# A change to a kernel

A Trainium2 kernel in Tile for eight cores. Each change is traced through the code before it is run; then its result is given, and at the end why.

## The inputs

From the reference program:

~~~python
D_MODEL = 1024
BATCH = 1
SEQ = 1024
DEPTH = 1
CHUNK = 64
N_META = 16
Q_BLOCK = 128
EPS = 1e-6
NEG_INF = -1e30
ROPE_BASE = 10000.0
FOX_HEADS = 8
FOX_HEAD_DIM = D_MODEL // (2 * FOX_HEADS)
FOX_WIDTH = FOX_HEADS * FOX_HEAD_DIM
MLA_HEADS = 8
MLA_NOPE_DIM = 64
MLA_ROPE_DIM = 32
MLA_V_DIM = D_MODEL // (2 * MLA_HEADS)
MLA_Q_RANK = D_MODEL // 4
MLA_KV_RANK = D_MODEL // 8
MLA_QK_DIM = MLA_NOPE_DIM + MLA_ROPE_DIM
MLA_WIDTH = MLA_HEADS * MLA_V_DIM
D_MIX = FOX_WIDTH + MLA_WIDTH
IN_SPLITS = (FOX_WIDTH, FOX_WIDTH, FOX_WIDTH, FOX_HEADS, FOX_WIDTH,
             MLA_Q_RANK, MLA_KV_RANK, MLA_ROPE_DIM, MLA_WIDTH)
D_IN = sum(IN_SPLITS)
kernel_name = "hybrid_fox_mla_parallel_heads"
_drawn_inputs = setup_float32
def setup_float32(seed: int = 0) -> dict:
    key = jax.random.key(0)
    ks = jax.random.split(key, 14)
    n = jax.random.normal
    f32 = jnp.float32
    return {
        "x": n(ks[0], (BATCH, SEQ, D_MODEL), f32),
        "meta": n(ks[1], (N_META, D_MODEL), f32),
        "norm_pre": 1.0 + 0.05 * n(ks[2], (DEPTH, D_MODEL), f32),
        "norm_post": 1.0 + 0.05 * n(ks[3], (DEPTH, D_MODEL), f32),
        "w_in": n(ks[4], (DEPTH, D_MODEL, D_IN), f32) * D_MODEL ** -0.5,
        "b_f": 2.0 + 0.5 * n(ks[5], (DEPTH, FOX_HEADS), f32),
        "q_norm": 1.0 + 0.05 * n(ks[6], (DEPTH, MLA_Q_RANK), f32),
        "w_uq": n(ks[7], (DEPTH, MLA_Q_RANK, MLA_HEADS * MLA_QK_DIM), f32) * MLA_Q_RANK ** -0.5,
        "kv_norm": 1.0 + 0.05 * n(ks[8], (DEPTH, MLA_KV_RANK), f32),
        "w_ukv": n(ks[9], (DEPTH, MLA_KV_RANK, MLA_HEADS * (MLA_NOPE_DIM + MLA_V_DIM)), f32) * MLA_KV_RANK ** -0.5,
        "w_out": n(ks[10], (DEPTH, D_MIX, D_MODEL), f32) * D_MIX ** -0.5,
    }
def setup_float32(seed=0):
    import zlib
    import numpy as np
    out = dict(_drawn_inputs(seed))
    spreads = {}
    factors = {'q_norm': 5.054, 'kv_norm': 3.14}
    for name, (base, spread) in spreads.items():
        noise = np.random.default_rng([zlib.crc32(name.encode()), seed]).standard_normal(out[name].shape)
        drawn = base * np.exp(spread * noise) if base else spread * noise
        out[name] = __import__('jax').numpy.asarray(drawn.astype(out[name].dtype))
    for name, factor in factors.items():
        out[name] = (out[name] * factor).astype(out[name].dtype)
    return out
def setup_inputs():
    return {k: jnp.asarray(v).astype(jnp.bfloat16) for k, v in setup_float32(0).items()}
~~~

## The kernel

This version passes the check below.

~~~python
import numpy as np
import ml_dtypes
from concourse import mybir
import concourse.bass as bass
from concourse.masks import make_identity
from concourse.libnrt import PhysicalAddress
from concourse import replica_groups as rgs
BF = mybir.dt.bfloat16
F32 = mybir.dt.float32
A = mybir.AluOpType
AF = mybir.ActivationFunctionType
X = mybir.AxisListType.X
PSUM = bass.MemoryType.PSUM
NEG = -1e30
EPS = 1e-6
def input_shard_spec():
    return {}
def _consts():
    p = np.arange(128)
    bf = ml_dtypes.bfloat16
    triS = np.where(p[None, :] > p[:, None], NEG, 0.0)
    triT = triS.T
    mlaS = np.where((p[None, :] >= 64) & (p[:, None] < 64), NEG, 0.0)
    mlaT = mlaS.T
    upper = (p[:, None] <= p[None, :])
    group = ((p[:, None] % 32) == (p[None, :] % 32))
    metacol = (p < 16)[:, None]
    cb = np.concatenate([triS, triT, mlaS, mlaT, upper, group, metacol], axis=1).astype(bf)
    pos = np.concatenate([np.arange(1024) + 16, np.minimum(p, 15)]).astype(np.float32)
    inv = np.float32(10000.0) ** (-np.arange(0, 32, 2, dtype=np.float32) / np.float32(32))
    ang = pos[:, None] * inv[None, :].astype(np.float32)
    rope = np.concatenate([np.cos(ang), np.sin(ang)], axis=1).astype(np.float32)
    return cb, rope
def kernel(tc, ins, outs):
    nc = tc.nc
    cb_np, rope_np = _consts()
    ALL = [list(range(8))]
    x = ins["x"][0]
    w_in = ins["w_in"][0].rearrange("(k p) c -> p k c", p=128)
    nc.scalar.preload_act_table_set("natural_log_exp_and_others")
    with tc.tile_pool(name="sb", bufs=1) as pool, \
            tc.tile_pool(name="rot", bufs=3) as rot, \
            tc.tile_pool(name="pp", bufs=1, space=PSUM) as pp, \
            tc.manual_schedule():
        def bank(tag, bufs, dt=F32, n=512):
            return pp.tile([128, n], dt, name=tag, tag=tag, bufs=bufs)
        def col(ap, n):
            return ap.rearrange("p (k o) -> p k o", o=1).broadcast_to([128, ap.shape[1], n])
        junkw = pool.tile([128, 512], BF, name="junkw")
        nc.vector.memset(junkw[:].bitcast(F32), 0.0)
        xT = pool.tile([128, 8, 1024], BF, name="xT")
        xTm = pool.tile([128, 8, 128], BF, name="xTm")
        g8 = pool.tile([8, 128], BF, name="g8")
        nc.sync.dma_start(out=g8[:], in_=ins["norm_pre"][0].rearrange("(k p) -> k p", p=128))
        def load_x(t0, t1):
            nc.sync.dma_start_transpose(out=xT[:, :, 128 * t0:128 * t1], in_=x[128 * t0:128 * t1, :])
        load_x(0, 1)
        ident_t = pool.tile([128, 128], BF, name="ident")
        make_identity(nc, ident_t[:])
        ident = ident_t[:]
        apid = nc.scalar.partition_id()
        dpid = nc.vector.partition_id()
        gpid = nc.gpsimd.partition_id()
        wqk_raw = pool.tile([128, 8, 128], BF, name="wqk_raw")
        wn_raw = pool.tile([128, 8, 193], BF, name="wn_raw")
        def load_w(eng, i, dst, off, n=64):
            eng.dma_start(out=dst, in_=w_in[:, :, bass.ds(i * n + off, n)])
        load_w(nc.scalar, apid, wqk_raw[:, :, 0:64], 0)
        load_w(nc.scalar, apid, wqk_raw[:, :, 64:128], 512)
        load_w(nc.scalar, apid, wn_raw[:, :, 0:64], 1024)
        load_x(1, 2)
        pid = nc.sync.partition_id()
        load_w(nc.gpsimd, gpid, wn_raw[:, :, 64:65], 1536, 1)
        load_x(2, 3)
        load_x(3, 4)
        nc.vector.memset(xTm[:].bitcast(F32), 0.0)
        nc.sync.dma_start_transpose(out=xTm[:, :, 0:16], in_=ins["meta"][:, :])
        load_x(4, 6)
        load_x(6, 8)
        wlat = pool.tile([128, 8, 416], BF, name="wlat")
        nc.sync.dma_start(out=wlat[:], in_=w_in[:, :, 2056:2472])
        cb_d = nc.inline_tensor(cb_np)
        cb = pool.tile([128, 769], BF, name="cb")
        nc.sync.dma_start(out=cb[:], in_=cb_d[:, :])
        triS, triT, mlaS, mlaT = (cb[:, 128 * n:128 * n + 128] for n in range(4))
        bfb = pool.tile([128, 1], BF, name="bfb")
        nc.sync.dma_start(out=bfb[:], in_=ins["b_f"][0:1, bass.ds(pid, 1)].partition_broadcast(128))
        norms = pool.tile([128, 3], BF, name="norms")
        nc.sync.dma_start(out=norms[:, 0:2], in_=ins["q_norm"][0].rearrange("(k p) -> p k", p=128))
        nc.sync.dma_start(out=norms[:, 2:3], in_=ins["kv_norm"][0].rearrange("(k p) -> p k", p=128))
        rope_d = nc.inline_tensor(rope_np)
        rope_own = pool.tile([128, 32], F32, name="rope_own")
        nc.sync.dma_start(out=rope_own[:], in_=rope_d[bass.ds(pid * 128, 128), :])
        rope_meta = pool.tile([128, 32], F32, name="rope_meta")
        nc.sync.dma_start(out=rope_meta[:], in_=rope_d[1024:1152, :])
        load_w(nc.sync, pid, wn_raw[:, :, 65:129], 1544)
        load_w(nc.sync, pid, wn_raw[:, :, 129:193], 2472)
        wuq = pool.tile([128, 2, 768], BF, name="wuq")
        nc.sync.dma_start(out=wuq[:], in_=ins["w_uq"][0].rearrange("(k p) c -> p k c", p=128))
        wukv = pool.tile([128, 1024], BF, name="wukv")
        nc.sync.dma_start(out=wukv[:], in_=ins["w_ukv"][0])
        wukv_own = pool.tile([128, 128], BF, name="wukv_own")
        nc.sync.dma_start(out=wukv_own[:], in_=ins["w_ukv"][0][:, bass.ds(pid * 128, 128)])
        wout = pool.tile([128, 8, 1024], BF, name="wout")
        gpost = pool.tile([128, 256], BF, name="gpost")
        xres = pool.tile([128, 4, 256], BF, name="xres")
        def late_loads():
            for n in range(2):
                nc.sync.dma_start(out=wout[64 * n:64 * n + 64, :, :],
                                  in_=ins["w_out"][0][512 * n:512 * n + 512, :].rearrange("(r p) c -> p r c", p=64))
            xv = x.rearrange("(q t) d -> t q d", q=4)
            for g in range(4):
                nc.sync.dma_start(out=gpost[32 * g:32 * g + 32, :],
                                  in_=ins["norm_post"][0, 256 * g:256 * g + 256].partition_broadcast(32))
                nc.sync.dma_start(out=xres[32 * g:32 * g + 32, :, :],
                                  in_=xv[bass.ds(pid * 32, 32), :, 256 * g:256 * g + 256])
        eps = pool.tile([128, 1], F32, name="eps")
        nc.vector.memset(eps[:], EPS)
        onec = pool.tile([128, 1], BF, name="onec")
        nc.vector.memset(onec[:], 1.0)
        one32 = pool.tile([128, 1], F32, name="one32")
        nc.vector.memset(one32[:], 1.0)
        ones9 = pool.tile([128, 9], F32, name="ones9")
        nc.vector.memset(ones9[:], 1.0)
        gps0 = pp.tile([128, 8], BF, name="gps0", tag="C", bufs=1)
        nc.tensor.transpose(gps0[:], g8[:], ident_t[0:8, 0:8])
        gpre = pool.tile([128, 8], BF, name="gpre")
        nc.vector.tensor_copy(gpre[:], gps0[:])
        metaG = pool.tile([128, 8, 128], BF, name="metaG")
        pay = pool.tile([128, 8, 322], BF, name="pay")
        qT = pool.tile([128, 1024], BF, name="qT")
        kT = pool.tile([128, 1152], BF, name="kT")
        nc.gpsimd.memset(qT[64:128, :].bitcast(F32), 0.0)
        nc.gpsimd.memset(kT[64:128, :].bitcast(F32), 0.0)
        nc.gpsimd.memset(qT[64:67, :], 1.0)
        nc.gpsimd.memset(kT[96:97, 0:1040], 1.0)
        V = pool.tile([128, 9, 65], BF, name="V")
        nc.gpsimd.memset(V[:, 0:8, 64:65], 1.0)
        ones32 = pool.tile([128, 128], F32, name="ones32")
        nc.gpsimd.memset(ones32[:], 1.0)
        ones32 = ones32[:]
        mcol = {}
        for h in ("fox", "mla"):
            mcol[h] = pool.tile([128, 8, 3], F32, name=f"mcol_{h}")
            nc.gpsimd.memset(mcol[h][:], -3e38)
        kn = pool.tile([128, 8, 97], BF, name="kn")
        nc.gpsimd.memset(kn[:, :, 96:97], 1.0)
        nc.gpsimd.tensor_tensor(metaG[:], xTm[:], col(gpre[:], 128), A.mult)
        nc.gpsimd.memset(pay[:].bitcast(F32), 0.0)
        nc.gpsimd.memset(pay[:, :, 320:321], 1.0)
        ygs_t = [pool.tile([128, 8, 256], BF, name=f"yg{p}") for p in range(4)]
        for yg in ygs_t:
            nc.gpsimd.memset(yg[:].bitcast(F32), 0.0)
        upper_t = pool.tile([128, 257], F32, name="upper_t")
        upper, group, mcolmask = upper_t[:, 0:128], upper_t[:, 128:256], upper_t[:, 256:257]
        knm = pool.tile([128, 97], BF, name="knm")
        Vm = pool.tile([128, 65], BF, name="Vm")
        kTm = pool.tile([128, 128], BF, name="kTm")
        nc.gpsimd.memset(kTm[:].bitcast(F32), 0.0)
        norm32 = pool.tile([128, 3], F32, name="norm32")
        bf32 = pool.tile([128, 1], F32, name="bf32")
        negm = pool.tile([128, 9], F32, name="negm")
        nc.gpsimd.memset(negm[:, 1:9], -1.0)
        def late_setup():
            nc.gpsimd.tensor_copy(upper_t[:], cb[:, 512:769])
            for dst in (V[:, 8, 64:65], knm[:, 96:97], Vm[:, 64:65]):
                nc.gpsimd.tensor_copy(dst, mcolmask)
            nc.gpsimd.tensor_scalar(norm32[:, 0:2], norms[:, 0:2], 96.0 ** -0.5, None, A.mult)
            nc.gpsimd.tensor_copy(norm32[:, 2:3], norms[:, 2:3])
            nc.gpsimd.tensor_copy(bf32[:], bfb[:])
            nc.gpsimd.tensor_scalar(negm[:, 0:1], mcolmask, -1.0, None, A.mult)
        wn = pool.tile([128, 8, 193], BF, name="wn")
        wqk = pool.tile([128, 8, 128], BF, name="wqk")
        nc.vector.scalar_tensor_tensor(wqk[:, :, 0:64], wqk_raw[:, :, 0:64], 0.125, col(gpre[:], 64), A.mult, A.mult)
        nc.vector.tensor_tensor(wqk[:, :, 64:128], wqk_raw[:, :, 64:128], col(gpre[:], 64), A.mult)
        def fold_wn(c0, c1, eng=None):
            (eng or nc.vector).tensor_tensor(wn[:, :, c0:c1], wn_raw[:, :, c0:c1], col(gpre[:], c1 - c0), A.mult)
        mix_started = []
        def warm(n, w=512):
            ps = bank("B", 2) if not mix_started else mbank()
            for _ in range(n):
                nc.tensor.matmul(ps[:, 0:w], lhsT=junkw[:, 0:128], rhs=junkw[:, 0:w], start=True, stop=True)
        r = pool.tile([128, 9], F32, name="r")
        rh = pool.tile([128, 9], BF, name="rh")
        rl = pool.tile([128, 9], BF, name="rl")
        z = pool.tile([128, 9], F32, name="z")
        rbs = pool.tile([128, 1152], F32, name="rbs")
        ssall = bank("O", 2)
        def blk(t):
            return xTm[:] if t == 8 else xT[:, :, 128 * t:128 * t + 128]
        def rstd(dst, src, n):
            nc.scalar.activation(dst, src, AF.Ln, bias=eps[:], scale=1.0 / n)
            nc.scalar.activation(dst, dst, AF.Exp, scale=-0.5)
        sqs, qkb, natb = {}, {}, {}
        def square(t, dve=False):
            sqs[t] = rot.tile([128, 8, 128], BF, name="sq", tag="sq", bufs=6)
            if dve:
                nc.vector.tensor_tensor(sqs[t][:], blk(t), blk(t), A.mult)
            else:
                nc.scalar.activation(sqs[t][:], blk(t), AF.Square)
        def qk_mm(t):
            if t % 2 == 0:
                qkb[t] = bank("A", 3)
            ps, src = qkb[t - t % 2], blk(t)
            for k in range(8):
                nc.tensor.matmul(ps[:, 128 * (t % 2):128 * (t % 2) + 128], lhsT=wqk[:, k, :], rhs=src[:, k, :],
                                 start=(k == 0), stop=(k == 7))
        def ss_mm(t):
            for k in range(8):
                nc.tensor.matmul(ssall[:, t:t + 1], lhsT=sqs[t][:, k, :], rhs=onec[:], start=(k == 0), stop=(k == 7))
        def r_of(t0, n):
            rr = r[:, t0:t0 + n]
            rstd(rr, ssall[:, t0:t0 + n], 1024)
            nc.vector.tensor_copy(rh[:, t0:t0 + n], rr)
            nc.vector.tensor_tensor(rl[:, t0:t0 + n], rr, rh[:, t0:t0 + n], A.subtract)
        nv = {}
        def natv(t):
            half, u = (1, t - 4) if t >= 4 else (0, t)
            if half not in nv:
                nv[half] = bank("B", 2)
            src = blk(t)
            for k in range(8):
                nc.tensor.matmul(nv[half][:, 65 * u:65 * u + 65], lhsT=src[:, k, :], rhs=wn[:, k, 0:65],
                                 start=(k == 0), stop=(k == 7))
        def natg(t, early=False):
            gb = bank("O", 2) if early else mbank()
            src = blk(t)
            for k in range(8):
                nc.tensor.matmul(gb[:, 0:128], lhsT=src[:, k, :], rhs=wn[:, k, 65:193], start=(k == 0), stop=(k == 7))
            nc.scalar.activation(gates[t // 4][:, t % 4, :], gb[:, 0:128], AF.Copy, scale=r[:, t:t + 1])
        ring = [0]
        def mbank(dt=F32, n=512):
            ring[0] += 1
            return bank("C", 1, dt, n) if ring[0] % 3 == 0 else bank("B", 2, dt, n)
        def rb_mm(t0, n):
            rb = bank("C", 1)
            for u in range(n):
                j = t0 + u
                o = rb[:, 128 * u:128 * u + 128]
                nc.tensor.matmul(o, lhsT=rh[:, j:j + 1].to_broadcast([128, 128]), rhs=ident, start=True, stop=False)
                nc.tensor.matmul(o, lhsT=rl[:, j:j + 1].to_broadcast([128, 128]), rhs=ident, start=False, stop=True)
            nc.scalar.copy(rbs[:, 128 * t0:128 * (t0 + n)], rb[:, 0:128 * n])
        def evac_z(half):
            t0, n = (4, 5) if half else (0, 4)
            src = nv[half][:, 0:65 * n].rearrange("p (b c) -> p b c", b=n)
            nc.vector.tensor_tensor(z[:, 1 + t0:5 + t0], src[:, 0:4, 64], r[:, t0:t0 + 4], A.mult)
            if half:
                nc.vector.tensor_tensor(z[:, 0:1], src[:, 4, 64:65], r[:, 8:9], A.mult)
        def evac_v(half):
            t0, n = (4, 5) if half else (0, 4)
            src = nv[half][:, 0:65 * n].rearrange("p (b c) -> p b c", b=n)
            nc.vector.tensor_tensor(V[:, t0:t0 + n, 0:64], src[:, :, 0:64], col(r[:, t0:t0 + n], 64), A.mult)
        def evac_qk(t0, n):
            c0, w = 128 * t0, 128 * n
            if t0 < 8:
                nc.vector.tensor_tensor(qT[0:64, c0:c0 + w], qkb[t0][0:64, 0:w], rbs[0:64, c0:c0 + w], A.mult)
            nc.vector.tensor_tensor(kT[0:64, c0:c0 + w], qkb[t0][64:128, 0:w], rbs[64:128, c0:c0 + w], A.mult)
        gates = [pool.tile([128, 4, 128], F32, name=f"gates{h}") for h in range(2)]
        gE = [pool.tile([128, 4, 128], F32, name=f"gE{h}") for h in range(2)]
        gs = [pool.tile([128, 4, 128], BF, name=f"gs{h}") for h in range(2)]
        def silu_a(h):
            nc.gpsimd.tensor_scalar(gE[h][:], gates[h][:], -1.0, 80.0, A.mult, A.min)
        def silu_b(h, step):
            if step == 0:
                nc.scalar.activation(gE[h][:], gE[h][:], AF.Exp)
            elif step == 1:
                nc.scalar.activation(gE[h][:], gE[h][:], AF.Ln, bias=one32[:])
            else:
                nc.scalar.activation(gE[h][:], gE[h][:], AF.Exp, scale=-1.0)
                nc.gpsimd.tensor_tensor(gs[h][:], gates[h][:], gE[h][:], A.mult)
        nz = pool.tile([128, 9], F32, name="nz")
        lf = pool.tile([128, 9], F32, name="lf")
        pre = pool.tile([128, 9], F32, name="pre")
        ncum = pool.tile([128, 9], F32, name="ncum")
        n3 = pool.tile([128, 9, 3], BF, name="n3")
        def logf_a():
            nc.vector.tensor_scalar(z[:], z[:], bf32[:, 0:1], None, A.add)
            nc.vector.scalar_tensor_tensor(nz[:], z[:], -1.0, z[:], A.mult, A.min)
            nc.scalar.activation(nz[:], nz[:], AF.Exp)
            nc.scalar.activation(nz[:], nz[:], AF.Ln, bias=one32[:])
        def logf_b():
            nc.vector.scalar_tensor_tensor(lf[:], z[:], 0.0, nz[:], A.min, A.subtract)
            nc.vector.tensor_tensor(lf[:, 0:1], lf[:, 0:1], mcolmask, A.mult)
            nc.vector.memset(pre[:, 0:1], 0.0)
            nc.vector.tensor_tensor_scan(pre[:, 1:9], ones9[:, 0:8], lf[:, 0:8], 0.0, A.mult, A.add)
        def cum_mm():
          cps = bank("O", 2)
          nc.tensor.matmul(cps[:, 0:9], lhsT=upper, rhs=lf[:], start=True, stop=False)
          nc.tensor.matmul(cps[:, 0:9], lhsT=ones32, rhs=pre[:], start=False, stop=True)
          return cps
        def cum_parts(cps):
          nc.vector.tensor_tensor(n3[:, :, 0], cps[:, 0:9], negm[:], A.mult)
          nc.vector.tensor_tensor(ncum[:], cps[:, 0:9], negm[:], A.mult)
          nc.vector.tensor_tensor(n3[:, :, 1], ncum[:], n3[:, :, 0], A.subtract)
          nc.vector.tensor_tensor(ncum[:], ncum[:], n3[:, :, 0], A.subtract)
          nc.vector.tensor_tensor(n3[:, :, 2], ncum[:], n3[:, :, 1], A.subtract)
        def cum_rows(c):
            js = range(4 * c, min(9, 4 * c + 4))
            cr = mbank() if c == 1 else bank("B", 2) if c < 2 else bank("C", 1)
            for u, j in enumerate(js):
                src = 0 if j == 8 else j + 1
                nc.tensor.matmul(cr[0:3, 128 * u:128 * u + 128], lhsT=n3[:, src, :], rhs=ident, start=True, stop=True)
            nn = 128 * len(js)
            nc.scalar.copy(kT[64:67, 512 * c:512 * c + nn], cr[0:3, 0:nn])
        ownG = pool.tile([128, 8, 128], BF, name="ownG")
        rown = pool.tile([128, 1], F32, name="rown")
        qn = pool.tile([128, 8, 96], BF, name="qn")
        rp = pool.tile([128, 8, 64], F32, name="rp")
        e = pool.tile([128, 8, 322], BF, name="e")
        ems_t = [pool.tile([128, 8, 32], BF, name=f"em{p}") for p in range(4)]
        chan = {}
        yos = []
        def send(dst, src, **kw):
            cc, sems = chan["cc"], chan["sems"]
            sem = sems.pop(0)
            inc = cc.remote_dma_broadcast_einops(dst, src, remote_sem=sem, **kw)
            cc.wait_inc(sem, inc, acquire=[dst])
        def rope(dst, src, tab, nh, scl, eng=None):
            eng = eng or nc.vector
            c = tab[:, 0:16].rearrange("p (o f) -> p o f", o=1).broadcast_to([128, nh, 16])
            s = tab[:, 16:32].rearrange("p (o f) -> p o f", o=1).broadcast_to([128, nh, 16])
            tmp = rot.tile([128, nh, 64], F32, name="rp", tag=f"rp{nh}", bufs=2)
            for o, (xs, t) in enumerate((((0, 16), c), ((16, 32), s), ((0, 16), s), ((16, 32), c))):
                if scl is None:
                    eng.tensor_tensor(tmp[:, :, 16 * o:16 * o + 16], src[:, :, xs[0]:xs[1]], t, A.mult)
                else:
                    eng.scalar_tensor_tensor(tmp[:, :, 16 * o:16 * o + 16], src[:, :, xs[0]:xs[1]], scl, t, A.mult, A.mult)
            eng.tensor_tensor(dst[:, :, 0:16], tmp[:, :, 0:16], tmp[:, :, 16:32], A.subtract)
            eng.tensor_tensor(dst[:, :, 16:32], tmp[:, :, 32:48], tmp[:, :, 48:64], A.add)
        latb = {}
        ro, rm = rown[:], r[:, 8:9]
        cl = pool.tile([128, 416], BF, name="cl")
        clm = pool.tile([128, 160], BF, name="clm")
        junk = pool.tile([128, 256], F32, name="junk")
        s2 = pool.tile([128, 3], F32, name="s2")
        rs2 = pool.tile([128, 3], F32, name="rs2")
        cT = pool.tile([128, 512], BF, name="cT")
        kr1 = pool.tile([128, 1, 32], BF, name="kr1")
        qr = pool.tile([128, 8, 32], F32, name="qr")
        def lat_mm():
            nc.vector.tensor_copy(rown[:], r[:, bass.ds(dpid, 1)])
            lat = bank("A", 3)
            for k in range(8):
                nc.tensor.matmul(lat[:, 0:416], lhsT=ownG[:, k, :], rhs=wlat[:, k, :], start=(k == 0), stop=(k == 7))
            return lat
        def lat_evac(lat):
            nc.vector.tensor_scalar(cl[:], lat[:, 0:416], ro, None, A.mult)
            nc.scalar.activation(junk[:], cl[:, 0:256], AF.Square, scale=256.0 ** -0.5, accum_out=s2[:, 0:1])
            nc.scalar.activation(junk[:, 0:128], cl[:, 256:384], AF.Square, scale=128.0 ** -0.5, accum_out=s2[:, 1:2])
            rstd(rs2[:, 0:2], s2[:, 0:2], 1)
            rope(kr1[:], cl[:, 384:416].rearrange("p (o f) -> p o f", o=1), rope_own[:], 1, None, nc.gpsimd)
            nc.gpsimd.tensor_copy(kn[:, :, 64:96], kr1[:].broadcast_to([128, 8, 32]))
        def lat_tp():
            tp = bank("O", 2, BF, 1024)
            for n in range(3):
                nc.tensor.transpose(tp[:, 128 * n:128 * n + 128], cl[:, 128 * n:128 * n + 128], ident)
            for n in range(3):
                nc.vector.tensor_scalar(cT[:, 128 * n:128 * n + 128], tp[:, 128 * n:128 * n + 128], norm32[:, n:n + 1], None, A.mult)
        def latm_mm():
            latm = bank("A", 3)
            for k in range(8):
                nc.tensor.matmul(latm[:, 0:160], lhsT=metaG[:, k, :], rhs=wlat[:, k, 256:416], start=(k == 0), stop=(k == 7))
            nc.vector.tensor_scalar(clm[:], latm[:, 0:160], rm, None, A.mult)
            rope(knm[:, 64:96].rearrange("p (o f) -> p o f", o=1), clm[:, 128:160].rearrange("p (o f) -> p o f", o=1),
                 rope_meta[:], 1, None, nc.gpsimd)
        def latm_act():
            nc.scalar.activation(junk[:, 0:128], clm[:, 0:128], AF.Square, accum_out=s2[:, 2:3])
            rstd(rs2[:, 2:3], s2[:, 2:3], 128)
        def latm_tp():
            tp = bank("A", 3, BF, 1024)
            nc.tensor.transpose(tp[:, 0:128], clm[:, 0:128], ident)
            nc.vector.tensor_scalar(cT[:, 384:512], tp[:, 0:128], norm32[:, 2:3], None, A.mult)
        def mla_q(n):
            qp = bank("A", 3)
            for k in range(2):
                nc.tensor.matmul(qp[:, 0:384], lhsT=cT[:, 128 * k:128 * k + 128], rhs=wuq[:, k, 384 * n:384 * n + 384],
                                 start=(k == 0), stop=(k == 1))
            v = qp[:, 0:384].rearrange("p (h c) -> p h c", h=4)
            nc.scalar.activation(qr[:, 4 * n:4 * n + 4, :], v[:, :, 64:96], AF.Copy, scale=rs2[:, 0:1])
            nc.scalar.activation(qn[:, 4 * n:4 * n + 4, 0:64], v[:, :, 0:64], AF.Copy, scale=rs2[:, 0:1])
            if n == 1:
                rope(qn[:, :, 64:96], qr[:], rope_own[:], 8, None, nc.gpsimd)
        def mla_kv(n):
            kvp = bank("A", 3)
            nc.tensor.matmul(kvp[:], lhsT=cT[:, 256:384], rhs=wukv[:, 512 * n:512 * n + 512], start=True, stop=True)
            v = kvp[:].rearrange("p (h c) -> p h c", h=4)
            if n == 0:
                nc.scalar.activation(kn[:, 0:4, 0:64], v[:, :, 0:64], AF.Copy, scale=rs2[:, 1:2])
                nc.scalar.activation(pay[:, 0:4, 256:320], v[:, :, 64:128], AF.Copy, scale=rs2[:, 1:2])
            else:
                nc.vector.tensor_scalar(kn[:, 4:8, 0:64], v[:, :, 0:64], rs2[:, 1:2], None, A.mult)
                nc.vector.tensor_scalar(pay[:, 4:8, 256:320], v[:, :, 64:128], rs2[:, 1:2], None, A.mult)
        def mla_kvm():
            kvm = bank("A", 3)
            nc.tensor.matmul(kvm[:, 0:128], lhsT=cT[:, 384:512], rhs=wukv_own[:], start=True, stop=True)
            nc.scalar.activation(knm[:, 0:64], kvm[:, 0:64], AF.Copy, scale=rs2[:, 2:3])
            nc.scalar.activation(Vm[:, 0:64], kvm[:, 64:128], AF.Copy, scale=rs2[:, 2:3])
        def mla_tk():
            tk = bank("A", 3, BF, 1024)
            for hh in range(8):
                nc.tensor.transpose(tk[0:97, 128 * hh:128 * hh + 128], kn[:, hh, :], ident)
            nc.scalar.copy(pay[0:97, :, 128:256], tk[0:97, :].rearrange("p (h c) -> p h c", h=8))
        def mla_tm():
            tm = bank("A", 3, BF, 1024)
            nc.tensor.transpose(tm[0:97, 0:128], knm[:], ident)
            nc.scalar.copy(kTm[0:97, :], tm[0:97, 0:128])
        def mla_tq():
            tq = bank("A", 3, BF, 1024)
            for hh in range(8):
                nc.tensor.transpose(tq[0:96, 128 * hh:128 * hh + 128], qn[:, hh, :], ident)
            nc.vector.tensor_copy(pay[0:96, :, 0:128], tq[0:96, :].rearrange("p (h c) -> p h c", h=8))
        def mla_send():
            send(e[:], pay[:], rearrange="R P S F -> S P R F")
        def q_of(h, i, rows):
            return qT[0:rows, 128 * i:128 * i + 128] if h == "fox" else e[0:rows, i, 0:128]
        def k_of(h, j, rows):
            if h == "fox":
                return kT[0:rows, 128 * j:128 * j + 128]
            return kTm[0:rows, :] if j == 8 else e[0:rows, j, 128:256]
        def v_of(h, j):
            if h == "fox":
                return V[:, j, :]
            return Vm[:] if j == 8 else e[:, j, 256:321]
        def kspan(h, j0, j1, rows):
            if h == "fox":
                return kT[0:rows, 128 * j0:128 * j1].rearrange("p (j c) -> p j c", c=128)
            return e[0:rows, j0:j1, 128:256]
        def max_meta(h):
            ps = mbank()
            for i in range(8):
                nc.tensor.matmul(ps[:, 16 * i:16 * i + 16], lhsT=q_of(h, i, 128), rhs=k_of(h, 8, 128)[:, 0:16],
                                 start=True, stop=True)
            nc.vector.tensor_reduce(mcol[h][:, :, 2], ps[:, 0:128].rearrange("p (i c) -> p i c", i=8), axis=X, op=A.max)
        def max_chunk(h, i, c):
            j0, j1 = 4 * c, min(i + 1, 4 * c + 4)
            n = 128 * (j1 - j0)
            ps = mbank()
            last = j1 == i + 1
            nc.tensor.matmul(ps[:, 0:n], lhsT=q_of(h, i, 128), rhs=kspan(h, j0, j1, 128), start=True, stop=not last)
            if last:
                nc.tensor.matmul(ps[:, n - 128:n], lhsT=ident, rhs=triS if h == "fox" else mlaS, start=False, stop=True)
            nc.vector.tensor_reduce(mcol[h][:, i, c:c + 1], ps[:, 0:n], axis=X, op=A.max)
            if i % 2 and last:
                mb = rot.tile([128, 2], BF, name="mb", tag="mb")
                nc.vector.tensor_reduce(mb[:], mcol[h][:, i - 1:i + 1, :], axis=X, op=A.max, negate=True)
                mbs[h, i // 2] = mb
        def max_block(h, i):
            for c in range(i // 4 + 1):
                max_chunk(h, i, c)
        mbs = {}
        def max_rows(h, p):
            mb = mbs[h, p]
            ps = mbank()
            for u in range(2):
                nc.tensor.matmul(ps[:, 128 * u:128 * u + 128], lhsT=mb[:, u:u + 1].to_broadcast([128, 128]), rhs=ident,
                                 start=True, stop=True)
            if h == "fox":
                nc.scalar.copy(qT[96:97, 256 * p:256 * p + 256], ps[96:97, 0:256])
            else:
                nc.scalar.copy(e[96:97, 2 * p:2 * p + 2, 0:128], ps[96:97, 0:256].rearrange("p (j c) -> p j c", c=128))
        mix = pool.tile([128, 8, 128], BF, name="mix")
        mixu = pool.tile([128, 8, 64], F32, name="mixu")
        Obank = {}
        def gate_fox(h):
            nc.gpsimd.tensor_tensor(mix[:, 4 * h:4 * h + 4, 0:64], mixu[:, 4 * h:4 * h + 4, :], gs[h][:, :, 0:64], A.mult)
        finished = set()
        pend = []
        def finish_pair(h, p):
            O = Obank.pop((h, p, "pair"))[:, 0:130].rearrange("p (u c) -> p u c", u=2)
            finished.update([(h, 2 * p), (h, 2 * p + 1)])
            rc = rot.tile([128, 2], F32, name="rc", tag="rc")
            nc.vector.reciprocal(rc[:], O[:, :, 64])
            if h == "fox":
                nc.vector.tensor_tensor(mixu[:, 2 * p:2 * p + 2, :], O[:, :, 0:64], col(rc[:], 64), A.mult)
                return
            for u in range(2):
                i = 2 * p + u
                nc.vector.scalar_tensor_tensor(mix[:, i, 64:128], O[:, u, 0:64], rc[:, u:u + 1], gs[i // 4][:, i % 4, 64:128],
                                               A.mult, A.mult)
        def finish_last(i, O):
            finished.add(("mla", i))
            rc = rot.tile([128, 1], F32, name="rcl", tag="rcl", bufs=2)
            nc.vector.reciprocal(rc[:], O[:, 64:65])
            nc.vector.scalar_tensor_tensor(mix[:, i, 64:128], O[:, 0:64], rc[:], gs[i // 4][:, i % 4, 64:128], A.mult, A.mult)
        def flush():
            P, grp = pend.pop(0)
            for u, (h, i, j) in enumerate(grp):
                alone = h == "mla" and i >= 6
                key = (h, i) if alone else (h, i // 2, "pair")
                if j == 8 and (alone or i % 2 == 0):
                    Obank[key] = bank("O", 2)
                o = 0 if alone else 65 * (i % 2)
                nc.tensor.matmul(Obank[key][:, o:o + 65], lhsT=P[:, 128 * u:128 * u + 128], rhs=v_of(h, j),
                                 start=(j == 8), stop=(j == i))
                if j == i and alone:
                    finish_last(i, Obank.pop(key))
                elif j == i and i % 2:
                    finish_pair(h, i // 2)
        def soft_group(grp):
            ps = bank("A", 3)
            for u, (h, i, j) in enumerate(grp):
                o = ps[:, 128 * u:128 * u + 128]
                diag = j == i
                nc.tensor.matmul(o, lhsT=k_of(h, j, 128), rhs=q_of(h, i, 128), start=True, stop=not diag)
                if diag:
                    nc.tensor.matmul(o, lhsT=ident, rhs=triT if h == "fox" else mlaT, start=False, stop=True)
            P = rot.tile([128, 512], BF, name="P", tag="P", bufs=4)
            n = 128 * len(grp)
            nc.scalar.activation(P[:, 0:n], ps[:, 0:n], AF.Exp, scale=1.0)
            pend.append((P, grp))
            if len(pend) > 2:
                flush()
        def tiles(h, i0, i1):
            return [(h, i, j) for i in range(i0, i1) for j in [8] + list(range(i + 1))]
        yw = outs[0][0]
        def piece(p):
            tp2 = mbank(BF, 1024)
            for u in range(2):
                nc.tensor.transpose(tp2[:, 128 * u:128 * u + 128], mix[:, 2 * p + u, :], ident)
            mt = rot.tile([128, 8, 32], BF, name="mt", tag="mt", bufs=4)
            nc.vector.tensor_copy(mt[:].rearrange("p s f -> p (s f)"), tp2[:, 0:256])
            em = ems_t[p]
            send(em[:], mt[:], rearrange="R P S F -> S P R F")
            return em
        ypb = {}
        def arms():
            for arm in tc.SwitchCoreId([mybir.EngineType.Pool], n=256):
                rank = arm.logical % 8
                node = arm.node_id_4
                phys = [rgs.logical_to_physical_core_id(arm.logical - rank + k, node) for k in range(8)]
                masks = [rgs.get_dma_mask_from_physical(one, phys[0]) for one in phys]
                yield rank, PhysicalAddress.from_phys(phys[0], node_id=node), masks, [bin(m).count("1") for m in masks]
        def to_root(p, yo):
            cc, sem = chan["cc"], chan["sems"].pop(0)
            yos.append((yo, sem))
            for rank, root, masks, incs in arms():
                cc.remote_dma(ygs_t[p][:, rank, :], yo[:], remote_sem=sem, local_sem=chan["sent"], pid=root.pnc,
                              routing_id=root.rid, dma_engine_mask=masks[rank])
        def collect(p):
            cc, sem = chan["cc"], yos[p][1]
            for rank, root, masks, incs in arms():
                if rank == 0:
                    cc.wait_inc(sem, sum(incs), acquire=[ygs_t[p][:]])
            for g in range(4):
                dst = yw[256 * p:256 * p + 256, 256 * g:256 * g + 256].rearrange("(r t) f -> t r f", r=8)
                nc.sync.dma_start(out=dst, in_=ygs_t[p][32 * g:32 * g + 32, :, :])
        def all_sent():
            cc = chan["cc"]
            for rank, root, masks, incs in arms():
                cc.wait_inc(chan["sent"], 4 * incs[rank], acquire_for_writing=[one[0][:] for one in yos],
                            block_collective=True)
        s1s = {}
        def outproj_a(p, half):
            em = ems[p]
            if half == 0:
                ypb[p] = bank("A", 3)
            yp = ypb[p]
            for rr_ in range(4 * half, 4 * half + 4):
                for g in range(4):
                    nc.tensor.matmul(yp[32 * g:32 * g + 32, 0:256], lhsT=em[:, rr_, :], rhs=wout[:, rr_, 256 * g:256 * g + 256],
                                     start=(rr_ == 0), stop=(rr_ == 7), tile_position=(0, 32 * g))
            if half == 0:
                return
            s1s[p] = rot.tile([128, 1], F32, name="s1", tag="s1", bufs=4)
            js = rot.tile([128, 256], F32, name="js", tag="js", bufs=2)
            nc.scalar.activation(js[:], yp[:, 0:256], AF.Square, scale=1.0 / 32, accum_out=s1s[p][:])
            t1s[p] = rot.tile([128, 256], F32, name="t1", tag="t1", bufs=2)
        t1s = {}
        def outproj_b(p):
            gps = mbank()
            nc.tensor.matmul(gps[:, 0:1], lhsT=group, rhs=s1s[p][:], start=True, stop=True)
            nc.vector.tensor_tensor(t1s[p][:], ypb.pop(p)[:, 0:256], gpost[:], A.mult)
            r1 = rot.tile([128, 1], F32, name="r1", tag="r1", bufs=2)
            rstd(r1[:], gps[:, 0:1], 1)
            r1s[p] = r1
        r1s = {}
        def outproj_c(p):
            t1, r1 = t1s[p], r1s[p]
            yo = rot.tile([128, 256], BF, name="yo", tag="yo", bufs=4)
            nc.vector.scalar_tensor_tensor(yo[:], t1[:], r1[:, 0:1], xres[:, p, :], A.mult, A.add)
            to_root(p, yo)
        warm(8)
        square(0)
        qk_mm(0)
        warm(1)
        square(1)
        qk_mm(1)
        fold_wn(0, 65)
        ss_mm(0)
        ss_mm(1)
        natv(0)
        natv(1)
        square(2)
        r_of(0, 2)
        qk_mm(2)
        natv(2)
        square(3)
        qk_mm(3)
        natv(3)
        rb_mm(0, 2)
        square(8, True)
        evac_qk(0, 2)
        ss_mm(2)
        ss_mm(3)
        ss_mm(8)
        r_of(2, 2)
        r_of(8, 1)
        qk_mm(8)
        natv(8)
        square(4)
        square(5, True)
        rb_mm(2, 2)
        evac_qk(2, 2)
        rb_mm(8, 1)
        evac_qk(8, 1)
        evac_z(0)
        evac_v(0)
        qk_mm(4)
        natv(4)
        qk_mm(5)
        natv(5)
        ss_mm(4)
        ss_mm(5)
        square(6)
        square(7, True)
        r_of(4, 2)
        rb_mm(4, 2)
        evac_qk(4, 2)
        qk_mm(6)
        natv(6)
        qk_mm(7)
        natv(7)
        nc.gpsimd.tensor_tensor(ownG[:], xT[:, :, bass.ds(gpid * 128, 128)], col(gpre[:], 128), A.mult)
        ss_mm(6)
        ss_mm(7)
        r_of(6, 2)
        late_setup()
        evac_z(1)
        logf_a()
        fold_wn(65, 193, nc.gpsimd)
        lat = lat_mm()
        rb_mm(6, 2)
        lat_evac(lat)
        logf_b()
        lat_tp()
        cps = cum_mm()
        cum_parts(cps)
        evac_qk(6, 2)
        evac_v(1)
        natg(0, True)
        cum_rows(2)
        cum_rows(0)
        mla_q(0)
        mla_q(1)
        outs_all = [e[:]] + [t[:] for t in ems_t] + [t[:] for t in ygs_t]
        with tc.collective(replica_groups=ALL, shared_outs=outs_all, sems=10) as cc:
            chan["cc"], chan["sems"], chan["sent"] = cc, list(cc.sems[:9]), cc.sems[9]
            max_meta("fox")
            max_block("fox", 0)
            max_block("fox", 1)
            mla_kv(0)
            mla_kv(1)
            cum_rows(1)
            natg(1, True)
            max_rows("fox", 0)
            max_block("fox", 2)
            max_block("fox", 3)
            mix_started.append(1)
            ems = {}
            outd, opened = [], {}
            clock = [0]
            when = {}
            def advance():
                clock[0] += 1
                for q in range(4):
                    if ("mla", 2 * q + 1) in finished and q not in fin:
                        fin[q] = clock[0]
                q = len(ems)
                if q in fin and clock[0] > fin[q] + (q < 2):
                    ems[q] = piece(q)
                    when[q] = clock[0]
                step = clock[0] - when[0] - 4 if 0 in when else -1
                if step in (0, 1):
                    outproj_a(0, step)
                elif step == 2:
                    outproj_b(0)
                elif step == 3:
                    outproj_c(0)
                    collect(0)
            fin = {}
            def chunks(h, p):
                return [(max_chunk, h, i, c) for i in (2 * p, 2 * p + 1) for c in range(i // 4 + 1)]
            f2, f3 = chunks("fox", 2), chunks("fox", 3)
            m0, m1, m2, m3 = (chunks("mla", p) for p in range(4))
            R = max_rows
            slots = [[(mla_tk,), f2[0], (mla_tq,), (mla_send,), (late_loads,), (latm_mm,), f2[1], (R, "fox", 1)],
                     [(natg, 2), f2[2], (latm_act,), (latm_tp,), f2[3]],
                     [(mla_kvm,), (natg, 3), (silu_a, 0), (R, "fox", 2), f3[0]],
                     [(mla_tm,), (natg, 4), f3[1]],
                     [(max_meta, "mla"), m0[0], m0[1], (natg, 5), (silu_b, 0, 0)],
                     [m1[0], (R, "mla", 0), m1[1], (silu_b, 0, 1)],
                     [(natg, 6), f3[2], (R, "mla", 1), f3[3], (silu_b, 0, 2)],
                     [m2[0], (natg, 7), (silu_a, 1)],
                     [m2[1], (R, "fox", 3), (gate_fox, 0)],
                     [m2[2]],
                     [m2[3], (silu_b, 1, 0)],
                     [m3[0]],
                     [m3[1]],
                     [(R, "mla", 2), m3[2]],
                     [m3[3], (silu_b, 1, 1)],
                     [(silu_b, 1, 2)],
                     [(R, "mla", 3)]]
            order = tiles("fox", 0, 6) + tiles("mla", 0, 4) + tiles("fox", 6, 8) + tiles("mla", 4, 8)
            gated = False
            for n in range(22):
                soft_group(order[4 * n:4 * n + 4])
                for fn, *arg in slots[n] if n < len(slots) else ():
                    fn(*arg)
                if ("fox", 7) in finished and not gated:
                    gate_fox(1)
                    gated = True
                advance()
                if n in (19, 20):
                    outproj_a(1, n - 19)
            outproj_b(1)
            flush()
            flush()
            outproj_a(2, 0)
            ems[3] = piece(3)
            outproj_c(1)
            collect(1)
            outproj_a(2, 1)
            outproj_b(2)
            outproj_c(2)
            outproj_a(3, 0)
            outproj_a(3, 1)
            collect(2)
            outproj_b(3)
            outproj_c(3)
            collect(3)
            all_sent()
~~~

## The check

Each version is built for the chip and then run in the instruction-level simulator with its race detector on. The run must end, and the outputs must be finite and agree with the reference within bounds. A version can fail by a data race, a semaphore race, a deadlock, NaN or inf, wrong values, a read of memory that it has not written, or a refusal by the build. The simulator fills memory that was never written with NaN and refuses most reads of bytes that still belong to an earlier tile. Tile gives a tile its slot at its first write; tiles of one tag take their slots in the order in which the code first writes them, while other ready work may be reordered; a deadlock over slots is found when the kernel is built.

## Change 1, to the kernel above

~~~diff
--- before.py
+++ after.py
@@ -77,14 +77,14 @@
         nc.sync.dma_start_transpose(out=xTm[:, :, 0:16], in_=ins["meta"][:, :])
         load_x(4, 6)
         load_x(6, 8)
-        wlat = pool.tile([128, 8, 416], BF, name="wlat")
-        nc.sync.dma_start(out=wlat[:], in_=w_in[:, :, 2056:2472])
         cb_d = nc.inline_tensor(cb_np)
         cb = pool.tile([128, 769], BF, name="cb")
         nc.sync.dma_start(out=cb[:], in_=cb_d[:, :])
         triS, triT, mlaS, mlaT = (cb[:, 128 * n:128 * n + 128] for n in range(4))
         bfb = pool.tile([128, 1], BF, name="bfb")
         nc.sync.dma_start(out=bfb[:], in_=ins["b_f"][0:1, bass.ds(pid, 1)].partition_broadcast(128))
+        wlat = pool.tile([128, 8, 416], BF, name="wlat")
+        nc.sync.dma_start(out=wlat[:], in_=w_in[:, :, 2056:2472])
         norms = pool.tile([128, 3], BF, name="norms")
         nc.sync.dma_start(out=norms[:, 0:2], in_=ins["q_norm"][0].rearrange("(k p) -> p k", p=128))
         nc.sync.dma_start(out=norms[:, 2:3], in_=ins["kv_norm"][0].rearrange("(k p) -> p k", p=128))
@@ -165,10 +165,11 @@
             nc.gpsimd.tensor_copy(upper_t[:], cb[:, 512:769])
             for dst in (V[:, 8, 64:65], knm[:, 96:97], Vm[:, 64:65]):
                 nc.gpsimd.tensor_copy(dst, mcolmask)
+            nc.gpsimd.tensor_copy(bf32[:], bfb[:])
+            nc.gpsimd.tensor_scalar(negm[:, 0:1], mcolmask, -1.0, None, A.mult)
+        def norm_setup():
             nc.gpsimd.tensor_scalar(norm32[:, 0:2], norms[:, 0:2], 96.0 ** -0.5, None, A.mult)
             nc.gpsimd.tensor_copy(norm32[:, 2:3], norms[:, 2:3])
-            nc.gpsimd.tensor_copy(bf32[:], bfb[:])
-            nc.gpsimd.tensor_scalar(negm[:, 0:1], mcolmask, -1.0, None, A.mult)
         wn = pool.tile([128, 8, 193], BF, name="wn")
         wqk = pool.tile([128, 8, 128], BF, name="wqk")
         nc.vector.scalar_tensor_tensor(wqk[:, :, 0:64], wqk_raw[:, :, 0:64], 0.125, col(gpre[:], 64), A.mult, A.mult)
@@ -619,52 +620,49 @@
         natv(4)
         qk_mm(5)
         natv(5)
+        square(6)
+        square(7, True)
+        late_setup()
         ss_mm(4)
         ss_mm(5)
-        square(6)
-        square(7, True)
-        r_of(4, 2)
-        rb_mm(4, 2)
-        evac_qk(4, 2)
+        ss_mm(6)
+        ss_mm(7)
+        r_of(4, 4)
         qk_mm(6)
         natv(6)
         qk_mm(7)
         natv(7)
         nc.gpsimd.tensor_tensor(ownG[:], xT[:, :, bass.ds(gpid * 128, 128)], col(gpre[:], 128), A.mult)
-        ss_mm(6)
-        ss_mm(7)
-        r_of(6, 2)
-        late_setup()
         evac_z(1)
         logf_a()
+        rb_mm(4, 4)
+        logf_b()
+        cps = cum_mm()
+        norm_setup()
         fold_wn(65, 193, nc.gpsimd)
+        cum_parts(cps)
         lat = lat_mm()
-        rb_mm(6, 2)
-        lat_evac(lat)
-        logf_b()
-        lat_tp()
-        cps = cum_mm()
-        cum_parts(cps)
+        evac_qk(4, 2)
         evac_qk(6, 2)
         evac_v(1)
-        natg(0, True)
         cum_rows(2)
         cum_rows(0)
-        mla_q(0)
-        mla_q(1)
+        max_meta("fox")
+        lat_evac(lat)
+        max_block("fox", 0)
+        max_block("fox", 1)
+        lat_tp()
+        cum_rows(1)
+        max_rows("fox", 0)
         outs_all = [e[:]] + [t[:] for t in ems_t] + [t[:] for t in ygs_t]
         with tc.collective(replica_groups=ALL, shared_outs=outs_all, sems=10) as cc:
             chan["cc"], chan["sems"], chan["sent"] = cc, list(cc.sems[:9]), cc.sems[9]
-            max_meta("fox")
-            max_block("fox", 0)
-            max_block("fox", 1)
+            max_block("fox", 2)
+            max_block("fox", 3)
+            mla_q(0)
+            mla_q(1)
             mla_kv(0)
             mla_kv(1)
-            cum_rows(1)
-            natg(1, True)
-            max_rows("fox", 0)
-            max_block("fox", 2)
-            max_block("fox", 3)
             mix_started.append(1)
             ems = {}
             outd, opened = [], {}
@@ -693,24 +691,24 @@
             f2, f3 = chunks("fox", 2), chunks("fox", 3)
             m0, m1, m2, m3 = (chunks("mla", p) for p in range(4))
             R = max_rows
-            slots = [[(mla_tk,), f2[0], (mla_tq,), (mla_send,), (late_loads,), (latm_mm,), f2[1], (R, "fox", 1)],
-                     [(natg, 2), f2[2], (latm_act,), (latm_tp,), f2[3]],
-                     [(mla_kvm,), (natg, 3), (silu_a, 0), (R, "fox", 2), f3[0]],
-                     [(mla_tm,), (natg, 4), f3[1]],
-                     [(max_meta, "mla"), m0[0], m0[1], (natg, 5), (silu_b, 0, 0)],
-                     [m1[0], (R, "mla", 0), m1[1], (silu_b, 0, 1)],
-                     [(natg, 6), f3[2], (R, "mla", 1), f3[3], (silu_b, 0, 2)],
-                     [m2[0], (natg, 7), (silu_a, 1)],
-                     [m2[1], (R, "fox", 3), (gate_fox, 0)],
+            slots = [[f2[0], (natg, 0), f2[1], (R, "fox", 1)],
+                     [f2[2], (mla_tk,), f2[3], (natg, 1)],
+                     [(mla_tq,), (mla_send,), (late_loads,), (R, "fox", 2), f3[0], (latm_mm,)],
+                     [f3[1], (natg, 2), (latm_act,)],
+                     [f3[2], (latm_tp,), f3[3], (natg, 3)],
+                     [(mla_kvm,), (R, "fox", 3), (silu_a, 0), (natg, 4)],
+                     [(mla_tm,), (natg, 5), (silu_b, 0, 0)],
+                     [(max_meta, "mla"), m0[0], m0[1], (natg, 6), (silu_b, 0, 1), (R, "mla", 0)],
+                     [m1[0], m1[1], (natg, 7), (silu_b, 0, 2)],
+                     [(R, "mla", 1), m2[0], (silu_a, 1)],
+                     [m2[1], (gate_fox, 0), (silu_b, 1, 0)],
                      [m2[2]],
-                     [m2[3], (silu_b, 1, 0)],
-                     [m3[0]],
-                     [m3[1]],
-                     [(R, "mla", 2), m3[2]],
-                     [m3[3], (silu_b, 1, 1)],
-                     [(silu_b, 1, 2)],
+                     [m2[3], m3[0]],
+                     [(R, "mla", 2), m3[1]],
+                     [m3[2], (silu_b, 1, 1)],
+                     [m3[3], (silu_b, 1, 2)],
                      [(R, "mla", 3)]]
-            order = tiles("fox", 0, 6) + tiles("mla", 0, 4) + tiles("fox", 6, 8) + tiles("mla", 4, 8)
+            order = tiles("fox", 0, 7) + tiles("mla", 0, 4) + tiles("fox", 7, 8) + tiles("mla", 4, 8)
             gated = False
             for n in range(22):
                 soft_group(order[4 * n:4 * n + 4])
@@ -725,17 +723,17 @@
             outproj_b(1)
             flush()
             flush()
+            outproj_c(1)
             outproj_a(2, 0)
             ems[3] = piece(3)
-            outproj_c(1)
             collect(1)
             outproj_a(2, 1)
             outproj_b(2)
             outproj_c(2)
             outproj_a(3, 0)
             outproj_a(3, 1)
-            collect(2)
             outproj_b(3)
             outproj_c(3)
+            collect(2)
             collect(3)
             all_sent()
~~~

### Trace

1. Hunks in order.
   - SP loads: `wlat` now follows `cb` and `bfb`.
   - `late_setup` loses its two `norm32` lines to a new `norm_setup`.
   - Prologue: `late_setup` comes earlier, `r_of(4, 4)` and `rb_mm(4, 4)` replace pairs, the forget chain goes before `lat_mm`, and `natg(0, True)` is dropped. `max_meta`, two max blocks, `cum_rows(1)` and `max_rows("fox", 0)` now precede the collective; `mla_q` moves inside it.
   - `slots` is rewritten. `order` becomes fox 0–6, mla 0–3, fox 7, mla 4–7.
   - Tail: `outproj_c(1)` is earlier, `collect(2)` later.
   - PSUM tags touched: A (3), B (2), C (1), O (2).

2. Loads and setup. Who writes `bf32`, `negm` and `mcolmask` before use? `late_setup()` now stands before `ss_mm(4)`; `logf_a` reads `bf32` later, `logf_b` reads `mcolmask` and `cum_parts` reads `negm` later still. `norm32` is first read in `lat_tp`, and `norm_setup()` comes before `lat_mm()`. `pid` is defined before the `bfb` load. No read is left without a writer.

3. `r_of(4, 4)` reads `ssall[:, 4:8]`; `ss_mm(4)` to `ss_mm(7)` all precede it. Is a square lost? Squares are written 0,1,2,3,8,4,5,6,7 in six slots. The eighth (6) needs square 1 released and the ninth (7) needs square 2 released; `ss_mm(1)` and `ss_mm(2)` come much earlier. Each `ss_mm` chain closes before the next `start=True`, which by the Trainium skill's PSUM page clears bits and not data, so the finished columns survive.

4. `rb_mm(4, 4)`: u = 0..3 fills columns 0..511 of one bank, 2 KiB exactly, and copies to `rbs[:, 512:1024]` of 1152. `evac_qk(4, 2)` reads 512..767 and `evac_qk(6, 2)` reads 768..1023, both after that copy. Legal and complete.

5. Prologue banks.
   - Tag A: qkb0, qkb2, qkb8, qkb4, qkb6, lat, then the `mla_q` banks. qkb6 needs one release, and qkb2 was evacuated. lat needs qkb8, evacuated by `evac_qk(8, 1)`. `mla_q(0)` and `mla_q(1)` need qkb4 and qkb6, both evacuated before the collective. `mla_kv(0)` needs lat, read by `lat_evac` earlier.
   - Tag B: nv0, nv1, then `cum_rows(0)`, then `max_meta` (ring 1). nv1 is last read by `evac_v(1)`, which precedes both.
   - Tag O: ssall, then cps. `lat_tp` follows, after ssall's last read in `r_of(4, 4)`. No cycle so far.

6. Does a fox maximum read unwritten rows? `max_meta("fox")` reads `kT` columns 1024..1039: rows 0:64 from `evac_qk(8, 1)`, rows 64:67 from `cum_rows(2)`, the rest from memset. `max_block("fox", 0)` and `(…, 1)` need `cum_rows(0)`, which is above them. Blocks 4–7 need columns 512..1023; `cum_rows(1)` comes before the collective. `max_rows("fox", 0)` writes `qT[96:97, 0:256]` only after the chunks and the meta maxima of blocks 0 and 1, so those maxima see a zero in row 96.

7. Row maxima against `order`. Block i has i+2 tiles. Fox 0..6 start at 0,2,5,9,14,20,27; mla 0..3 at 35,37,40,44; fox 7 at 49; mla 4..7 at 58,64,71,79; the total is 88 = 22·4.
   - Fox 2 starts in group 1; `(R, "fox", 1)` is in slot 0.
   - Fox 4 is in group 3; R fox 2 is in slot 2, after `f2[3]` in slot 1.
   - Fox 6 is in group 6; R fox 3 is in slot 5, after `f3[3]` in slot 4.
   - Mla 0 is in group 8; R mla 0 is in slot 7, after `m0[1]`.
   - Mla 2 is in group 10; R mla 1 is in slot 9, after `m1[1]` in slot 8.
   - Mla 4 is in group 14; R mla 2 is in slot 13, after `m2[3]` in slot 12.
   - Mla 6 is in group 17; R mla 3 is in slot 16, after `m3[3]` in slot 15.
   All hold.

8. MLA data. `pay` is filled by `mla_kv` before the loop, `mla_tk` in slot 1 and `mla_tq` in slot 2, then `(mla_send,)`. The first read of `e` is in slot 7, behind `cc.wait_inc(sem, inc, acquire=[dst])`. `latm_mm` in slot 2, `latm_act` in 3, `latm_tp` in 4, `mla_kvm` in 5 and `mla_tm` in 6 run in dependency order, and `max_meta` "mla" follows in slot 7. `wout` is loaded from slot 2 and first used at n = 17.

9. Gates. `natg` 0–3 finish in slot 4 and `silu_a` 0 is in slot 5. `natg` 7 is in slot 8 and `silu_a` 1 in slot 9. `gs[0]` is written in slot 8; its first reader is `gate_fox` 0 in slot 10. `gs[1]` is written in slot 15. Fox 7 ends at tile 57, group 14, flushed at n = 16, so `gate_fox(1)` follows `gs[1]`. Mla 5 ends in group 17, flushed at n = 19.

10. The O bank, the sharpest question: pair 3 of fox now straddles mla 0–3. `(fox, 6, 8)` is tile 27, group 6, and opens the bank at n = 8. It is released only after tile 57 at n = 16. In between, mla pair 0 (tiles 35–39) and mla pair 1 (40–48) each open an O bank. Live at once: fox pair 3 plus one mla pair, that is 2 of 2. Mla pair 1 is flushed first at n = 12, after `finish_pair("mla", 0)` at n = 11.
    Strict rotation would hand mla pair 1 the bank of fox pair 3, whose end lies behind it on TensorE, and would close a cycle. Slots, however, are taken from a pool of free slots, so the bank freed by mla pair 0 serves. Mla pair 2 at tile 58 takes the bank of mla pair 1.

11. Does the split spoil fox 6's sum? Its chain closes at tile 34. Fox 7's `start=(j == 8)` clears bits over the bank, but columns 0..64 keep their data and receive no further matmul. `finish_pair` reads both after tile 57. Values survive.

12. Pieces. Mla 1 ends in group 9, flushed at n = 11, so `fin[0]` = 12 and `piece(0)` runs at clock 14 (n = 13), after `gate_fox(0)`. Mla 3 gives `fin[1]` = 15 and `piece(1)` at clock 17 (n = 16). Mla 5 gives `piece(2)` at clock 21 (n = 20). Steps 0..3 of output 0 fall at n = 17..20, inside the loop. `outproj_a(1, …)` at n = 19, 20 finds `ems[1]`.
    Tag A there: yp0, s18, s19, yp1, s20, s21. yp0 is freed by `outproj_b(0)` at n = 19 just before yp1 opens. After the loop `outproj_b(1)` frees yp1 before yp2.

13. Semaphores: 1 for `e`, 4 pieces and 4 roots pop the nine, in the same order on every core. `collect(2)` after `outproj_c(3)` still follows `outproj_c(2)`, and `collect(1)` follows `outproj_c(1)`. Each send precedes its wait in the program. Tag `t1` with two slots: b(2) needs c(0) done (n = 20), and b(3) needs c(1) done, both earlier.

14. Forecast: every moved read has its writer ahead of it, and masks, maxima and bank lifetimes hold. The riskiest new access is the O bank of fox pair 3, held from n = 8 to n = 16; two tiles are live at most, and `finish_pair("mla", 0)` frees the other bank. Deadlock over that tag is the only serious alternative. The version is expected to pass.

Verdict before the run: it passes the check (chance of passing: 80 in 100).

### Result

The version passed the check.

## Why change 1 passed

A near version read memory that it had not written, or went out of bounds:

~~~text
concourse.bass_interp.WorkerFailure: Worker process crashed during simulation: 1 (exit code 1), 2 (exit code 1), 3 (exit code 1), 4 (exit code 1), 5 (exit code 1), 6 (exit code 1), 7 (exit code 1), 8 (exit code 1)
Worker 1 raised RuntimeError: Attempt to read data for sbuf tensor qT_179 (id: 32) accessed memory that's partially uninitialized
(The other workers' errors are in this exception's `raised`, and on stderr.)
~~~

From that version to this one:

~~~diff
--- before.py
+++ after.py
@@ -644,4 +644,5 @@
         lat = lat_mm()
         evac_qk(4, 2)
+        evac_qk(6, 2)
         evac_v(1)
         cum_rows(2)
@@ -652,5 +653,4 @@
         max_block("fox", 1)
         lat_tp()
-        evac_qk(6, 2)
         cum_rows(1)
         max_rows("fox", 0)
~~~

The easiest place to break was `max_meta("fox")`, which the change moves from inside the collective up to the line after `cum_rows(0)`. Its loop is `for i in range(8)` and reads `q_of(h, i, 128)`, so it needs all of `qT[0:128, 0:1024]`, though the max blocks beside it need only blocks 0 and 1.

Rows 64 to 127 come from the memsets. Rows 0 to 63 of columns 768 to 1023 have one writer, `evac_qk(6, 2)`, which here stands after `evac_qk(4, 2)` and before `max_meta("fox")`. The original kernel had it before the collective, ahead of the same call.

The near version put `evac_qk(6, 2)` after `lat_tp()`, behind `max_meta("fox")`. At i = 6 and 7 the matmul then read 64 rows nobody had written. The message names `qT` and "partially uninitialized", which fits the memset upper rows; the reader is `max_meta`, since it alone reads those columns before the late write, and the two versions differ only in where that write stands.

The deciding rule comes from code and message: a read depends on writes traced before it, and one traced later does not feed it. On a chip the near version would likely use stale bytes (not run).

The trace in hindsight. The forecast was right. Step 6 came nearest the real risk, but tested only the key side and the row-96 writes: it followed `kT` columns 1024..1039 and never asked who fills `qT` for i = 6 and 7. Step 4 noted that `evac_qk(6, 2)` follows the `rbs` copy, not that it precedes `max_meta`; so step 14's "every moved read has its writer ahead of it" is true, with this one unproved. Recounted, the tile starts, groups, piece clocks and nine semaphores hold. Step 10 rested on the builder's choice of free slots; the result settles that the O bank held from n = 8 to n = 16 builds and runs.

To carry over. When a call is moved earlier, expand its loop over every operand: a helper that covers all blocks needs the last block's writer ahead of it, even if its neighbours use only the first blocks.
